# A change to a kernel

A Trainium2 kernel in raw Bass. Each change is traced through the code before it is run; then its result is given, and at the end why.

## The inputs

From the reference program:

~~~python
D_MODEL = 1024
BATCH = 1
SEQ = 512
DEPTH = 1
PLE_DIM = 256
D_MIX = D_MODEL
CONV_WIDTH = D_MIX // 2
CONV_HEADS = 8
POOL_WIDTH = D_MIX - CONV_WIDTH
POOL_WINDOWS = (2, 4, 8, 16)
POOL_GROUP = POOL_WIDTH // len(POOL_WINDOWS)
IN_PROJ_WIDTH = 3 * CONV_WIDTH + POOL_WIDTH
CONV_K = 3
PEER_HEADS = 8
PEER_QDIM = 256
PEER_HALF = PEER_QDIM // 2
N_KEYS = 128
N_EXPERTS = N_KEYS * N_KEYS
PEER_TOPK = 16
TOKEN_BLOCK = 128
EPS = 1e-6
DEPTH_2 = 2
CTX_LEN = 256
GRID_W = 64
N_MIXERS = 3
ROPE_BASE = 10000.0
BLOCK = 128
A_HEADS = 16
A_KV_HEADS = 4
A_GROUP = A_HEADS // A_KV_HEADS
A_HEAD_DIM = D_MODEL // A_HEADS
A_WIDTH = A_HEADS * A_HEAD_DIM
A_KV_WIDTH = A_KV_HEADS * A_HEAD_DIM
A_IN = 2 * A_WIDTH + 2 * A_KV_WIDTH
WINDOW = 128
B_HEADS = 16
B_NOPE = 64
B_ROPE = 32
B_V = 64
B_Q_LORA = D_MODEL // 2
B_KV_LORA = D_MODEL // 4
B_WIDTH = B_HEADS * B_V
B_IN = B_Q_LORA + B_KV_LORA + B_ROPE + B_WIDTH
C_INNER = 2 * D_MODEL
C_HEAD_DIM = 64
C_HEADS = C_INNER // C_HEAD_DIM
def setup_inputs(seed=0):
    out = dict(first_inputs(seed))
    for name, value in second_inputs(seed + 1).items():
        if name != "x":
            out[name + "_2"] = value
    return out
def setup_inputs(seed=0):
    import zlib
    import numpy as np
    out = dict(_drawn_inputs(seed))
    spreads = {}
    factors = {'g_ple': 7.696,
     'ctx_2': 3.675,
     'ada_b_2': 7.697,
     'norm_g_2': 8.0,
     'a_sink_2': 8.0,
     'b_q_norm_2': 8.0,
     'b_w_uq_2': 3.58,
     'b_kv_norm_2': 8.0}
    for name, (base, spread) in spreads.items():
        noise = np.random.default_rng([zlib.crc32(name.encode()), seed]).standard_normal(out[name].shape)
        drawn = base * np.exp(spread * noise) if base else spread * noise
        out[name] = __import__('jax').numpy.asarray(drawn.astype(out[name].dtype))
    for name, factor in factors.items():
        out[name] = (out[name] * factor).astype(out[name].dtype)
    return out
~~~

## The kernel

This version passes the check below. Parts that the changes do not touch are left out, as marked.

~~~python
import math
from collections import Counter
import numpy as np
import concourse.bass as bass
from concourse import mybir
from concourse.alu_op_type import AluOpType as ALU
F32 = mybir.dt.float32
F32R = mybir.dt.float32r
U32 = mybir.dt.uint32
AF = mybir.ActivationFunctionType
AX = mybir.AxisListType
P = 128
T = 512
NT = T // P
C = 256
TC = T + C
D = 1024
KC = D // P
# ... lines 19 to 28 left out
HID_RING, DOWN_RING, ROW_RING, ADA_RING = 4, 3, 4, 2
PICKED = P
N = T - PICKED
GROUP = 8
JOB_ROWS = [0, 0, 6, 10, 10, 10, 10, 10]
ROW_LAG = sum(JOB_ROWS) + 6
STAGE = 32
STAGES = N // STAGE
BLOCK = 8
QUAD = 4
# ... lines 39 to 44 left out
UNITS = dict(w_in=16, w_o=8, w_q=16, up=KEYS, down=KEYS, ple=8, a_k=2, a_v=2, a_gate=8, a_q=8, a_out=8,
# ... lines 46 to 49 left out
def columns(parts):
    at, out = 0, {}
    for name, n in parts.items():
        out[name] = (at, n)
        at += n
    return out, at
VEC, N_VEC = columns(VECTORS)
CON, N_CON = columns(CONSTANTS)
FIRST, N_UNITS = columns(UNITS)
def unit(name, n=0):
    return FIRST[name][0] + n
W_IN = [12, 13, 14, 15, 4, 8, 5, 9, 6, 10, 7, 11, 0, 1, 2, 3]
MIX_ORDER = [4, 5, 6, 7, 0, 1, 2, 3]
NORMS = {"mix": (KC, T, 0), "ffn": (KC, T, 4), "ple": (KC, T, 0), "a_ctx": (KC, C, 3), "a_x": (KC, T, 2),
         "final": (KC, T, 3), "b_ctx": (KC, C, 7), "b_x": (KC, T, 6), "b_ckv_x": (2, T, 4), "b_ckv_ctx": (2, C, 3),
# ... lines 65 to 70 stand in the diff
SQUARES += [(name, c) for name in ("b_ctx", "b_x") for c in (6, 7)]
SQUARES += [("b_ckv_x", 0), ("b_ckv_x", 1), ("b_ckv_ctx", 0), ("b_ckv_ctx", 1)] + [("b_cq", c) for c in range(4)]
SQUARES += [("out", c) for c in range(KC)]
SQUARE_RING = 3
LAG = 3
class Signals:
    def __init__(self, nc, known):
        self.nc, self.known = nc, known
        self.sems, self.count, self.value = {}, Counter(), {}
    def sem(self, name):
        if name not in self.sems:
            self.sems[name] = self.nc.alloc_semaphore(name)
        return self.sems[name]
    def tick(self, name, key, by=1):
        assert (name, key) not in self.value, (name, key)
        self.count[name] += by
        self.value[name, key] = self.count[name]
        return self.sem(name), by
    def at(self, name, key):
        value = self.known[name, key] if self.known else 1
        return self.sem(name), value
def write(nc, d, known):
    s = Signals(nc, known)
    tick, at = s.tick, s.at
    nc.alloc_sbuf_tensor("fence", [P, 92 * T], F32)
    arena = nc.alloc_sbuf_tensor_at("arena", [P, 92 * T], F32, offset=SBUF_AT)
    def area(first, *shape):
        flat = arena[:, first * T:first * T + math.prod(shape)]
# ... lines 99 to 103 left out
    def columns_at(first, n):
        return arena[:, first:first + n]
    def rounded(name, first, *shape):
        return nc.alloc_sbuf_tensor_at(name, [P, *shape], F32R, offset=SBUF_AT + first * T * 4)[
            tuple(slice(None) for _ in range(len(shape) + 1))]
    slots = [area(2 * i, KC, P) for i in range(RING)]
    h = area(16, KC, T)
    xn = area(24, KC, T)
    xh, xl = rounded("x_high", 48, KC, T), rounded("x_low", 56, KC, T)
    c_both = rounded("ctx_both", 24, KC, 2 * C)
    ch, cl = c_both[:, :, 0:C], c_both[:, :, C:2 * C]
    hh, hl = rounded("hidden_high", 38, DOWN_RING, N), rounded("hidden_low", 41, DOWN_RING, N)
    wh = [rounded(f"weights{i}_high", 64 + 4 * i, KC, P) for i in range(2)]
    wl = [rounded(f"weights{i}_low", 66 + 4 * i, KC, P) for i in range(2)]
    vec = nc.alloc_sbuf_tensor("vec", [P, N_VEC], F32)
    con = nc.alloc_sbuf_tensor("con", [P, N_CON], F32)
    ones = nc.alloc_sbuf_tensor("ones", [P, P], F32)
    eps = nc.alloc_sbuf_tensor("eps", [P, 2], F32)
    ada = nc.alloc_sbuf_tensor("ada", [P, 2, 3, KC, 2], F32)
    rstd = nc.alloc_sbuf_tensor("rstd", [P, T], F32)
    squares = [nc.alloc_sbuf_tensor(f"square{i}", [P, T], F32) for i in range(SQUARE_RING)]
    gathered = nc.alloc_sbuf_tensor("gathered", [P, T], F32)[:, :]
    fin_gain = nc.alloc_sbuf_tensor("fin_gain", [P, KC], F32)
    small = nc.alloc_sbuf_tensor("small", [P, 16, 8], F32)
    psum = nc.alloc_psum_tensor("psum", [P, 8 * T], F32)
    bank = [psum[:, b * T:(b + 1) * T] for b in range(8)]
    def V(name, col=0):
        first = VEC[name][0] + col
        return vec[:, first:first + 1]
    def K(name, rows=slice(0, P)):
        first, n = CON[name]
        return con[rows, first:first + n]
    z, up = area(32, 4, T), area(36, 4, T + 2 * PAD)
    win = [columns_at(first * T, T + 2 * PAD) for first in (41, 43)]
    pool_w, sub_keys, inv_count = area(80, 4, P), area(85, 16, KEYS), area(76, 4, T)
    pooled = area(72, 4, T)
    mix = area(24, KC, T)
# ... lines 141 to 169 left out
    rows = [area(first, D) for first in (14, 72, 74, 80)]
# ... lines 171 to 184 left out
    prob = [columns_at(first * T, 641) for first in (36, 38, 46, 90)]
# ... lines 186 to 198 left out
    wq_at = (slice(0, 96), slice(96, 224))
# ... lines 200 to 202 left out
    b_probt = [[area(first + 3 * half, TC // P, 2 * P) for half in range(2)] for first in (64, 10)]
    rope_rows = (slice(64, 96), slice(32, 64))
    head_rows = (slice(0, 96), slice(0, P))
# ... lines 206 to 208 left out
    sums = {name: gathered_2 if name in ("final", "b_ctx") else gathered for name in GATHERED}
    inverse = {name: rstd_2 if name in ("a_ctx", "final", "b_ctx", "b_ckv_ctx") else rstd for name in NORMS}
    def square(name, c):
        return squares[SQUARES.index((name, c)) % SQUARE_RING][:, 0:NORMS[name][1]]
    def square_read(name, c):
        if name in GATHERED and c < KC - 1:
            return "gathered", (name, max(c, 1))
        return "norm_sum", (name, c)
    norm_src = {"mix": h, "ffn": h, "ple": h, "final": h, "a_x": h, "b_x": h, "out": h, "a_ctx": ctx, "b_ctx": ctx,
                "b_cq": cq, "b_ckv_x": ckv[:, :, 0:T], "b_ckv_ctx": ckv[:, :, T:TC]}
    norm_dst = norm_src | {"mix": xn, "ffn": xn, "ple": xn, "out": xn, "a_ctx": hc, "b_ctx": hc}
    def normed_at(name, c):
        return xn_a[:, c % 4, :] if name in ("a_x", "b_x") else norm_dst[name][:, c, :]
    def gain_of(name, c):
        of = {"mix": "g_mix", "ffn": "g_ffn", "ple": "g_ple", "final": "g_final", "out": "final_g", "b_cq": "q_norm",
# ... lines 224 to 226 left out
        if name == "a_x":
# ... lines 228 to 230 left out
    def shift_of(name, c):
        if name in ("mix", "ffn", "ple"):
# ... lines 233 to 278 left out
        used += more
    FETCH_AT = {}
    for j in range(JOBS):
        for k, row in enumerate(ROWS_AT["job", j]):
            n = JOB_UNIT[j] + (k + 1) * (JOB_UNIT[j + 1] - JOB_UNIT[j]) // JOB_ROWS[j] + 1
            FETCH_AT.setdefault(min(n, UNDER_ROUTER), []).append(row)
    GELU_AT = {}
    for at_step, step in enumerate(ROW_STEPS):
        for j in ROWS_AT[step]:
            if ROWS[j][0] == "u" and ROWS[j][1] % GROUP == GROUP - 1:
                GELU_AT.setdefault(ROW_STEPS[at_step + 1], []).append(ROWS[j][1] // GROUP)
    def a_tiles(t):
        if t >= NT:
            return T, [4, 5]
        k0, k1 = max(0, t - 1), min(NT, t + 2)
# ... lines 294 to 312 stand in the diff
                PE.wait_ge(*at("low", (parts, k)))
            PE.matmul(bank[b], wh[w][:, k, :], xh[:, k, :], start=start, stop=False)
            PE.matmul(bank[b], wh[w][:, k, :], xl[:, k, :], start=False, stop=False)
            last = PE.matmul(bank[b], wl[w][:, k, :], xh[:, k, :], start=False, stop=stop)
            if stop:
                last.then_inc(*tick("unit", u))
        def on_x_pair(u, banks, parts):
            PE.wait_ge(*at("weights", u))
            for i in range(KC + LAG):
                if i < KC:
                    chunk(u, banks[0], i, parts, i == 0, i == KC - 1)
                if i == LAG:
                    PE.wait_ge(*at("weights", u + 1))
                if i >= LAG:
                    chunk(u + 1, banks[1], i - LAG, None, i == LAG, i == KC - 1 + LAG)
# ... lines 328 to 344 left out
            PE.wait_ge(*low_done(u))
            dense(u, b, xh, xl, T, m, parts, KC, ("unit", u), order)
        def on_context(u, b, m=P, parts=None):
            w = u % 2
            PE.wait_ge(*at("weights", u))
            for k in range(KC):
                if parts is not None:
                    PE.wait_ge(*at("low", (parts, k)))
                if k:
                    PE.matmul(bank[b][0:m, 0:C], wl[w][:, k, 0:m], ch[:, k, :], start=False, stop=False)
                last = PE.matmul(bank[b][0:m, :], wh[w][:, k, 0:m], c_both[:, k, :], start=k == 0, stop=k == KC - 1)
                if k == 0:
                    PE.matmul(bank[b][0:m, 0:C], wl[w][:, k, 0:m], ch[:, k, :], start=False, stop=False)
            last.then_inc(*tick("unit_ctx", u))
        def on_both(u, b, bc, m=P, parts=(None, None)):
# ... lines 360 to 365 stand in the diff
            if n < 2:
                continue
            if n >= 4:
                PE.wait_ge(*at(*taken(n - 4)))
            on_x(unit("w_in", n), n % 4)
            if n == 12:
                PE.wait_ge(*at("pool_w_loaded", 0))
                for g in range(4):
                    PE.wait_ge(*at("pooled", g))
                    PE.matmul(bank[4 + g], pool_w[:, g, :], pooled[:, g, :], start=True, stop=True).then_inc(
                        *tick("pool_sum", g))
        for n in range(8):
            if n < 4:
                PE.wait_ge(*at(*taken(12 + n)))
            else:
                PE.wait_ge(*at("mixed_in", n - 4))
# ... lines 382 to 387 stand in the diff
            if n < 4:
                PE.wait_ge(*at("mixed_in", 4 + n))
            else:
                PE.wait_ge(*at(("q_a", "q_v")[n % 2], n - 4))
            on_x(unit("w_q", n), n % 4)
        PE.wait_ge(*at("con_loaded", 0))
        PE.wait_ge(*at("sub_keys_loaded", 0))
        for half in range(2):
            for c in range(KC // 2):
                last = PE.transpose(bank[6 + half][0:PICKED, c * P:(c + 1) * P], xn[:, half * KC // 2 + c, 0:PICKED],
                                    K("ident"))
            last.then_inc(*tick("x_turned", half))
        def up_unit(i):
# ... lines 401 to 407 stand in the diff
        def keys_of(job):
            t, heads = job // 2, range(job % 2 * 4, job % 2 * 4 + 4)
            for i in range(2):
                if job == 0 and i == 0:
                    PE.wait_ge(*at("q_a", 14))
                    PE.wait_ge(*at("q_v", 15))
                elif job >= 2:
                    PE.wait_ge(*at("found", (job - 2, i)))
                for n, head in enumerate(heads):
                    last = PE.matmul(bank[job % 2 * 2 + i][:, n * KEYS:(n + 1) * KEYS],
                                     q[:, head * 2 + i, t * P:(t + 1) * P], sub_keys[:, head * 2 + i, :], start=True, stop=True)
                last.then_inc(*tick("keyed", (job, i)))
        for n in range(UNDER_ROUTER):
            up_unit(n)
            if n == 0:
# ... lines 423 to 460 left out
                last = PE.matmul(out, wl[w][:, n, :], hh[:, r, :], start=False, stop=e == KEYS - 1)
                if n == KC - 1:
                    last.then_inc(*tick("unit", u))
                if e == KEYS - 1:
                    if n == 0:
                        PE.wait_ge(*at("row_used", len(ROWS) - 1))
                    PE.matmul(bank[n][:, 0:PICKED], row_acc[:, n * P:(n + 1) * P], K("ident"), start=True,
                              stop=True).then_inc(*tick("summed_down", n))
        def embed(n):
            for k in range(2):
                last = PE.matmul(bank[4 + n % 4], ple_w[:, k, n, :], emb[:, k, :], start=k == 0, stop=k == 1)
            last.then_inc(*tick("embedded", n))
        norm_sums("ple")
        PE.wait_ge(*at("ple_loaded", 0))
        PE.wait_ge(*at("emb_loaded", 0))
# ... lines 476 to 481 stand in the diff
            on_x(unit("ple", n), n % 2)
            if n == 2:
                norm_sums("a_ctx")
            if n >= 4:
                PE.wait_ge(*at("ple_gated", n - 4))
                embed(n)
        def rope(key, dst, b, rows, rot):
# ... lines 489 to 509 stand in the diff
        on_context(unit("a_v", 0), 7)
        PE.wait_ge(*at("kt", 0))
        rope(("k", 0), kt[:, 0, :], 6, P, K("rot_a"))
        dense(unit("a_v", 0), 2, xh, xl, T, P, None, KC, ("unit", unit("a_v", 0)))
        PE.wait_ge(*at("rooted", "final"))
        on_context(unit("a_v", 1), 3)
        PE.wait_ge(*at("roped", ("k", 0)))
        PE.wait_ge(*at("kt", 1))
        rope(("k", 1), kt[:, 1, :], 6, P, K("rot_a"))
        PE.wait_ge(*at("kt_ctx", 1))
        dense(unit("a_v", 1), 0, xh, xl, T, P, None, KC, ("unit", unit("a_v", 1)))
        def v_turn(p):
            if p:
                PE.wait_ge(*at("vt", 0))
# ... lines 524 to 557 left out
        def a_scores(j):
            i, _, t = a_job(j)
            p = i % 2
            lo, tiles = a_tiles(t)
            both = [(SC[half], slice(64 * half, 64 * half + 64)) for half in range(2)]
# ... lines 563 to 571 left out
            if t < NT:
                first = tiles[0]
                for sc, rows in both:
                    PE.matmul(sc[:, lo:T], qr[i][rows, t * P:(t + 1) * P], kt[rows, p, first * P:(tiles[-3] + 1) * P],
# ... lines 576 to 587 left out
        def a_turn(j):
# ... lines 589 to 592 left out
            for half in range(2):
                PE.wait_ge(*at("normed", ("a", j + half)))
# ... lines 595 to 598 left out
        def turn(key, j, probs, n):
            PE.wait_ge(*at("normed", (key, j)))
# ... lines 601 to 605 left out
        def a_weigh(i, piece):
# ... lines 607 to 613 left out
            for half in range(2):
                kv = 2 * (i % 2) + half
                rows = slice(64 * half, 64 * half + 64)
# ... lines 617 to 633 left out
        for j in range(0, A_JOBS, 2):
            i, _, t = a_job(j)
# ... lines 636 to 642 left out
            a_weigh(7, piece)
        PE.wait_ge(*at("a_gated", (7, 1)))
        for n in range(6):
            if n >= 3:
                PE.wait_ge(*at("a_out", n - 3))
            elif n < 2:
                PE.wait_ge(*at("exped", ("a", A_JOBS - 2 + n)))
            else:
                PE.wait_ge(*at("prob_t", ("a", A_JOBS - 1)))
            on_both(unit("a_out", n), 2 * (n % 3), 2 * (n % 3) + 1, parts=("a_go_x", "a_go_ctx") if n == 0 else (None, None))
        PE.wait_ge(*at("a_out", 3))
        on_context(unit("a_out", 6), 1)
        PE.wait_ge(*at("a_out", 4))
        on_context(unit("a_out", 7), 3)
        for k in range(KC):
# ... lines 658 to 669 stand in the diff
        for n in range(4):
            if n >= 2:
                PE.wait_ge(*at("ckv_ctx", n - 2))
            on_x(unit("b_q", n), B_BANKS[n])
            if n == 0:
                PE.wait_ge(*at("kr_x", 1))
                PE.wait_ge(*at("ckv", 1))
                rope(("kr", 0), kh[0][:, 0, :], 0, 96, K("rot_b", slice(0, 96))[:, 0:96])
                norm_sums("b_ckv_x")
            elif n == 1:
                PE.wait_ge(*at("kr_ctx", 1))
                norm_sums("b_ckv_ctx")
        for n in range(KC):
            if n < 4:
                PE.wait_ge(*at("cq", n))
            elif n == 4:
                PE.wait_ge(*at("roped", ("kr", 1)))
            else:
                PE.wait_ge(*at("rooted", ("b_ckv_x", "b_ckv_ctx", "b_cq")[n - 5]))
# ... lines 689 to 692 left out
        PE.wait_ge(*at("normed", ("b_ckv_ctx", 1)))
# ... lines 694 to 703 left out
        def project(pair, step):
            w = pair % 2
            if step == 0:
# ... lines 707 to 709 left out
                else:
                    PE.wait_ge(*at("vp", 9))
                    PE.wait_ge(*at("normed", ("b_cq", 3)))
# ... lines 713 to 769 left out
            if pair < 7 and j % 8 < 6:
                project(pair + 1, j % 8)
            if j >= 4:
                for piece in range(sum(B_PIECES[:j % 4]), sum(B_PIECES[:j % 4 + 1])):
                    b_weigh((j - 4) // 8, (j - 4) // 4 % 2, piece)
        for piece in range(6):
            b_weigh(7, 1, piece)
        for n in range(KC):
            b = 2 * (n % 4)
            if n >= 4:
                PE.wait_ge(*at("b_out", n - 4))
            elif n == 0:
                PE.wait_ge(*at("exped", ("b", B_JOBS - 1)))
                PE.wait_ge(*at("prob_t", ("b", B_JOBS - 1)))
            elif n == 3:
# ... lines 785 to 790 stand in the diff
            if u >= N_UNITS:
                return
            ACT.wait_ge(*at(f"slot{u % RING}_loaded", u))
            if u >= 2:
                ACT.wait_ge(*at("unit", u - 2))
            ACT.activation(wh[u % 2], slots[u % RING], AF.Copy).then_inc(*tick("weights_high", u))
        def square_chunk(name, c):
            at_ring = SQUARES.index((name, c))
            if at_ring >= SQUARE_RING:
                ACT.wait_ge(*at(*square_read(*SQUARES[at_ring - SQUARE_RING])))
            scale = {"a_x": V("g_final", c), "final": EPS ** 0.5}.get(name, 1.0)
            ACT.activation(square(name, c), norm_src[name][:, c, :], AF.Square, scale=scale).then_inc(
                *tick("squared", (name, c)))
        def root(name):
            chunks, width, b = NORMS[name]
# ... lines 806 to 811 stand in the diff
            for c in range(NORMS[name][0]):
                high = norm_parts(name)[0][:, c, :]
                ACT.wait_ge(*at("normed", (name, c)))
                if shift_of(name, c) is None:
                    ACT.activation(high, normed_at(name, c), AF.Copy).then_inc(*tick("high", (name, c)))
                else:
                    ACT.activation(high, normed_at(name, c), AF.Identity, bias=shift_of(name, c)).then_inc(
                        *tick("high", (name, c)))
        def load_root_table():
            ACT.activation(small[:, 0, 0:1], eps[:, 0:1], AF.Sqrt)
        def high_part(name, k, src, high):
            ACT.activation(high, src, AF.Copy).then_inc(*tick("high", (name, k)))
        load_root_table()
        for c in range(KC):
            ACT.wait_ge(*at(f"x{c // 2}_loaded", 0))
            square_chunk("mix", c)
# ... lines 828 to 830 left out
        root("mix")
        highs("mix")
        for n in range(16):
# ... lines 834 to 843 left out
            if n % 2 == 0 and 6 <= n <= 12:
                c = (n - 6) // 2
                ACT.wait_ge(*at("z", c))
                ACT.activation(mix[:, c, :], z[:, c, :], AF.Copy, scale=V("conv_w", 4 + c)).then_inc(*tick("conv0", c))
        for g in range(4):
            ACT.wait_ge(*at("pool_sum", g))
            ACT.activation(mix[:, 4 + g, :], bank[4 + g], AF.Copy, scale=V("pool_scale", g)).then_inc(
                *tick("pool_scaled", 3 - g))
        ACT.wait_ge(*at("unit", unit("w_in", 15)))
        for c in MIX_ORDER:
            ACT.wait_ge(*(at("convolved", c) if c < 4 else at("pool_scaled", 7 - c)))
            high_part("mixer", c, mix[:, c, :], xh[:, c, :])
        load_root_table()
        for n in range(8):
            high_weights(unit("w_o", n) + 1)
            if n:
                ACT.wait_ge(*at("mixed_in", n - 1))
                square_chunk("ffn", n - 1)
        ACT.wait_ge(*at("con_loaded", 0))
        ACT.wait_ge(*at("mixed_in", 7))
        square_chunk("ffn", 7)
        high_weights(unit("w_q", 1))
        root("ffn")
        highs("ffn")
# ... lines 868 to 874 left out
        def one_hots(i):
# ... lines 876 to 884 left out
            ACT.activation(group, group, AF.Relu, bias=ones[:, 0:1], scale=-1.0).then_inc(*tick("hot1_odd", i))
# ... lines 886 to 906 left out
        def gelu_rows(step):
            for g in GELU_AT.get(step, []):
                part = row_act[:, g * GROUP:(g + 1) * GROUP]
                ACT.wait_ge(*at("row_used", ROWS.index(("u", (g + 1) * GROUP - 1))))
                ACT.activation(part, part, AF.Gelu_apprx_tanh).then_inc(*tick("row_act", g))
# ... lines 912 to 937 left out
        for n in range(1, KEYS - UNDER_ROUTER):
# ... lines 939 to 942 left out
            if n in (KEYS - UNDER_ROUTER - 5, KEYS - UNDER_ROUTER - 3):
                for part in (0, 1):
                    ACT.wait_ge(*at(f"g_out{part}", STAGES - 2 + part))
# ... lines 946 to 962 left out
        for c in range(KC):
            ACT.wait_ge(*at("peer_added", c))
            square_chunk("ple", c)
        high_weights(unit("ple", 1))
        root("ple")
        highs("ple")
        def square_final(c):
            ACT.wait_ge(*at("ple_added", c))
            square_chunk("a_x", c)
            square_chunk("final", c)
        for n in range(KC):
            u = unit("ple", n)
# ... lines 975 to 995 left out
        root("a_x")
        root("final")
        highs("a_x")
# ... lines 999 to 1045 left out
        def a_turn(j):
# ... lines 1047 to 1054 left out
            if near:
                first = tiles[0] * 2 * P + (t + 1) * P
                where = local[:, first:first + near * 2 * P].rearrange("p (n c) -> p n c", c=2 * P)[:, :, 0:P]
# ... lines 1058 to 1079 left out
        for n in range(6):
            high_weights(unit("a_out", n) + 1)
            if n:
                ACT.wait_ge(*at("a_out", n - 1))
                square_chunk("b_ctx", n - 1)
                square_chunk("b_x", n - 1)
        high_weights(unit("a_out", 7))
        ACT.wait_ge(*at("a_out", 5))
        square_chunk("b_ctx", 5)
        square_chunk("b_x", 5)
        for c in (6, 7):
            ACT.wait_ge(*at("a_ctx_out", c))
            square_chunk("b_ctx", c)
        root("b_ctx")
        highs("b_ctx")
        ACT.wait_ge(*at("a_out", 6))
        square_chunk("b_x", 6)
        high_weights(unit("b_kv"))
        ACT.wait_ge(*at("a_out", 7))
        square_chunk("b_x", 7)
        high_weights(unit("b_kv", 1))
        root("b_x")
        highs("b_x")
# ... lines 1103 to 1129 left out
        for n in range(KC):
# ... lines 1131 to 1139 left out
            if n == 0:
                ACT.wait_ge(*at("cq", 3))
                square_chunk("b_cq", 3)
                ACT.wait_ge(*at("normed", ("b_ckv_x", 1)))
# ... lines 1144 to 1148 left out
        def project(pair, step):
            k, q = kh[pair % 2], qh[pair % 2]
            if step < 2:
                cols, n = (slice(0, T), T) if step == 0 else (slice(T, TC), C)
# ... lines 1153 to 1186 left out
        load_root_table()
        for n in range(KC):
            high_weights(unit("b_out", n) + 1)
            if n:
                ACT.wait_ge(*at("b_out", n - 1))
                square_chunk("out", n - 1)
        ACT.wait_ge(*at("b_out", 7))
        square_chunk("out", 7)
        root("out")
    def vector(DVE):
        DVE.wait_ge(*at("vec_loaded", 0))
        def low_weights(u):
            if u >= N_UNITS:
                return
            DVE.wait_ge(*at("weights_high", u))
# ... lines 1202 to 1214 stand in the diff
                high, low = (x[:, c, :] for x in norm_parts(name))
                shift = shift_of(name, c)
                DVE.wait_ge(*at("high", (name, c)))
                DVE.scalar_tensor_tensor(low, normed_at(name, c), 0.0 if shift is None else shift, high.bitcast(F32),
                                         ALU.add, ALU.subtract).then_inc(*tick("low", (name, c)))
            invert(name)
            chunks = NORMS[name][0]
            for c in range(chunks):
                normalise_chunk(name, c)
                if name in SPLIT_NORMS and c:
                    low_part(c - 1)
            if name in SPLIT_NORMS:
                low_part(chunks - 1)
        def low_part(name, k, src, high, low):
            DVE.wait_ge(*at("high", (name, k)))
# ... lines 1230 to 1233 left out
        def modulate(u):
            for j in ADA_AT[u]:
                DVE.wait_ge(*at(f"ada{j % ADA_RING}_in", j))
                for i in range(2):
                    if j and i == 0:
                        DVE.wait_ge(*at("ada_used", (j - 1, 0)))
                    DVE.scalar_tensor_tensor(ada_w[j % ADA_RING] if i else spent, ada_w[j % ADA_RING], 1.0,
                                             cond[:, i, :], ALU.mult, ALU.mult,
# ... lines 1242 to 1245 left out
        norm("mix")
        DVE.wait_ge(*at("cond", 0))
        for n in range(16):
# ... lines 1249 to 1255 left out
            elif n % 2 and n < 12:
# ... lines 1257 to 1259 left out
                DVE.tensor_tensor(z[:, c, :], bank[n % 4], z[:, c, :], ALU.mult).then_inc(*tick(*taken(n)))
            elif n >= 8 and n % 2 == 0:
                c = (n - 8) // 2
                y = mix[:, c, :]
                DVE.wait_ge(*at("conv0", c))
                step(("conv1", c), DVE.scalar_tensor_tensor(y[:, 1:T], z[:, c, 0:T - 1], V("conv_w", c), y[:, 1:T],
                                                            ALU.mult, ALU.add))
                DVE.scalar_tensor_tensor(y[:, 0:T - 1], z[:, c, 1:T], V("conv_w", 8 + c), y[:, 0:T - 1],
                                         ALU.mult, ALU.add).then_inc(*tick("conv2", c))
            if n >= 12:
# ... lines 1270 to 1272 left out
                DVE.tensor_tensor(mix[:, c, :], bank[n % 4], mix[:, c, :], ALU.mult).then_inc(*tick(*taken(n)))
        for c in MIX_ORDER:
            if c >= 4:
                DVE.wait_ge(*at("pool_scaled", 7 - c))
            low_part("mixer", c, mix[:, c, :], xh[:, c, :], xl[:, c, :])
# ... lines 1278 to 1286 left out
        norm("ffn")
# ... lines 1288 to 1295 left out
        def finish_gates(job):
            t, cols = job // 2, slice(job % 2 * 64, job % 2 * 64 + 64)
# ... lines 1298 to 1301 left out
            DVE.tensor_tensor(gate[:, t, cols].rearrange("p (n k) -> p n k", k=TOPK), e,
                              tot.rearrange("p (t o) -> p t o", o=1).to_broadcast([P, NT, TOPK]), ALU.mult).then_inc(
                                  *tick("gated", job))
            DVE.wait_ge(*at("gated", job))
        def route(job):
            tile, cols = job // 2, slice(job % 2 * 64, job % 2 * 64 + 64)
# ... lines 1308 to 1336 left out
            for t in range(NT):
                last = DVE.tensor_tensor(
                    cand[:, t, :].rearrange("p (a b) -> p a b", a=TOPK),
                    val[:, 0, t, :].rearrange("p (a o) -> p a o", o=1).to_broadcast([P, TOPK, TOPK]),
                    val[:, 1, t, :].rearrange("p (o b) -> p o b", o=1).to_broadcast([P, TOPK, TOPK]), ALU.add)
# ... lines 1342 to 1356 left out
            DVE.tensor_tensor(ex[job % 2], top, top[:, :, 0:1].to_broadcast([P, NT, TOPK]), ALU.subtract).then_inc(
# ... lines 1358 to 1362 left out
            iota16 = iota[:, 0:TOPK].rearrange("p (o a) -> p o a", o=1).to_broadcast([P, NT * TOPK, TOPK])
            for i in range(2):
                place = abf[:, i, :, :].rearrange("p t (k o) -> p (t k) o", o=1).to_broadcast([P, NT * TOPK, TOPK])
                step(("eq", job, i), DVE.tensor_tensor(eq, iota16, place, ALU.is_equal))
                for t in range(NT):
                    e = eq[:, t * TOPK:(t + 1) * TOPK, :]
                    last = DVE.tensor_tensor(
                        e, e, indf[:, i, t, :].rearrange("p (o a) -> p o a", o=1).to_broadcast([P, TOPK, TOPK]), ALU.mult)
# ... lines 1371 to 1374 left out
        def use_row(j):
            table, entry = ROWS[j]
            one = rows[j % ROW_RING]
            DVE.wait_ge(*at(f"row{j % ROW_RING}_in", j))
            if table == "u":
                if entry == 0:
                    DVE.wait_ge(*at("x_rows", 1))
                DVE.scalar_tensor_tensor(one, one, 1.0, x_rows, ALU.mult, ALU.mult,
                                         accum_out=row_act[:, entry:entry + 1]).then_inc(*tick("row_used", j))
                return
            group = slice(entry, entry + GROUP)
            if entry % GROUP == 0:
# ... lines 1387 to 1389 left out
                DVE.tensor_tensor(row_w[:, group], row_act[:, group], gate[:, 0, group], ALU.mult).then_inc(
# ... lines 1391 to 1393 left out
            if entry == 0:
                DVE.tensor_scalar(row_acc, one, weight_of, None, ALU.mult).then_inc(*tick("row_used", j))
            else:
                DVE.wait_ge(*at("row_used", ROWS.index(("v", entry - 1))))
                DVE.scalar_tensor_tensor(row_acc, one, weight_of, row_acc, ALU.mult, ALU.add).then_inc(
                    *tick("row_used", j))
        for job in range(JOBS):
            route(job)
            if job == 1:
                step("choice", DVE.scalar_tensor_tensor(choice_f, idx[0][:, 0, :], float(KEYS), idx[1][:, 0, :],
                                                        ALU.mult, ALU.add))
                DVE.tensor_copy(chosen.bitcast(U32), choice_f).then_inc(*tick("chosen", 0))
        finish_gates(JOBS - 1)
        keys = iota.rearrange("p (o k) -> p o k", o=1).to_broadcast([P, QUAD, KEYS])
        def one_hots(i):
            b = i % 4
            first = PICKED + i * QUAD
            if i >= 4:
                DVE.wait_ge(*at("scattered", i - 4))
            if i % 2 == 0:
                wide = entry[1][:, first:first + QUAD].rearrange("p (j o) -> p j o", o=1).to_broadcast([P, QUAD, KEYS])
                DVE.tensor_tensor(hot1[:, b * QUAD:(b + 1) * QUAD, :], keys, wide, ALU.is_equal).then_inc(
                    *tick("hot1_even", i))
            for j in range(QUAD):
                t = first + j
                last = DVE.tensor_scalar(hot0[:, b * QUAD + j, :], iota, entry[0][:, t:t + 1], entry[2][:, t:t + 1],
                                         ALU.is_equal, ALU.mult)
# ... lines 1421 to 1428 left out
        def weigh_hidden(e):
            one = hidden[:, e % HID_RING, :].rearrange("p (s t) -> p s t", t=STAGE)
# ... lines 1431 to 1434 left out
            DVE.tensor_tensor(one, one, gates, ALU.mult).then_inc(*tick("weighted", e))
# ... lines 1436 to 1455 left out
        step("biased", DVE.tensor_tensor(biased, biased, ada_b.rearrange("p (a o) -> p a o", o=1).to_broadcast([P, 48, 2]),
                                         ALU.add))
        ng = vec[:, VEC["norm_g"][0]:VEC["norm_g"][0] + 16].rearrange("p (l c) -> p l c", c=KC)
        for j in range(2):
            for layer in range(2):
                gain = ada[:, layer, 1, :, j]
                DVE.scalar_tensor_tensor(gain, gain, 1.0, ng[:, layer, :], ALU.add, ALU.mult).then_inc(
                    *tick("gains", (j, layer)))
        DVE.wait_ge(*at("gains", (0, 0)))
        first = VEC["g_final"][0]
        step("fin_gain", DVE.tensor_tensor(fin_gain[:, :], ada[:, 0, 1, :, 0], vec[:, first:first + KC], ALU.mult))
        sinks = vec[:, VEC["sink"][0]:VEC["sink"][0] + 16]
        DVE.wait_ge(*at("peer_added", 7))
        low_weights(unit("ple", 1))
        norm("ple")
        for n in range(KC):
            if n:
                low_weights(unit("ple", n) + 1)
            DVE.wait_ge(*at("sigmoid", n))
            DVE.wait_ge(*at("embedded", n))
            DVE.tensor_tensor(sig[n % 2], sig[n % 2], bank[4 + n % 4], ALU.mult).then_inc(*tick("ple_gated", n))
# ... lines 1477 to 1482 left out
        norm("a_x")
        def rope(key, dst, b, rows, cos, sin, rotated=None):
            DVE.wait_ge(*at("rotated", rotated or key))
            DVE.tensor_tensor(tmp[rows, 0:T], bank[b][rows, 0:T], sin, ALU.mult).then_inc(*tick("rope_sin", key))
            step(("rope_cos", key), DVE.tensor_tensor(dst[rows, 0:T], dst[rows, 0:T], cos, ALU.mult))
            DVE.tensor_tensor(dst[rows, 0:T], dst[rows, 0:T], tmp[rows, 0:T], ALU.add).then_inc(*tick("roped", key))
            DVE.wait_ge(*at("roped", key))
        def context_sum(u, b, dst, rows=slice(0, P)):
            DVE.wait_ge(*at("unit_ctx", u))
            return DVE.tensor_reduce(dst, bank[b][rows, :].rearrange("p (a c) -> p c a", a=2), AX.X, ALU.add)
        def a_rope(key, dst, b):
            rope(key, dst, b, slice(0, P), K("cos_a"), K("sin_a"))
# ... lines 1495 to 1503 left out
        invert("final")
        for n in range(KC):
            u = unit("a_gate", n)
            low_weights(u + 1)
            normalise_chunk("final", n)
            context_sum(u, 2 * (n % 4) + 1, a_go[:, n, T:TC]).then_inc(*tick("a_gate_ctx", n))
        for i in range(8):
# ... lines 1511 to 1516 left out
            DVE.tensor_scalar(qr[i][:, T:TC], qr[i][:, T:TC], A_SCALE, None, ALU.mult).then_inc(*tick("qr_ctx", i))
# ... lines 1518 to 1525 left out
        def normalise(key, j, probs, n):
            pr, sm = probs[j % len(probs)], small[:, j % 16, :]
            DVE.wait_ge(*at("exped", (key, j)))
            step(("inverse", key, j), DVE.reciprocal(sm[:, 3:4], sm[:, 2:3]))
            DVE.tensor_scalar(pr[:, 0:n], pr[:, 0:n], sm[:, 3:4], None, ALU.mult).then_inc(*tick("normed", (key, j)))
# ... lines 1531 to 1536 left out
        def a_gates(i, part):
            chunk = (i % 2) * 4 + i // 2
            where, n = (slice(0, T), T) if part == 0 else (slice(T, TC), C)
            go = a_go[:, chunk, where]
            DVE.wait_ge(*at("weighed", ("a", i, part)))
            DVE.tensor_tensor(go, bank[6][:, 0:n], go, ALU.mult).then_inc(*tick("a_gated", (i, part)))
        a_maxima(0)
        a_maxima(1)
        for j in range(0, A_JOBS, 2):
            i, _, t = a_job(j)
# ... lines 1547 to 1563 left out
        def context_out(n, b):
            gain = ada[:, 0, 2, n, 1:2]
            DVE.wait_ge(*at("unit_ctx", unit("a_out", n)))
            step(("a_ctx_out", n), DVE.scalar_tensor_tensor(ctx[:, n, :], bank[b][:, 0:C], gain, ctx[:, n, :],
                                                            ALU.mult, ALU.add))
            DVE.scalar_tensor_tensor(ctx[:, n, :], bank[b][:, C:2 * C], gain, ctx[:, n, :],
                                     ALU.mult, ALU.add).then_inc(*tick("a_ctx_out", n))
        def x_out(n, b):
            DVE.wait_ge(*at("unit", unit("a_out", n)))
            DVE.scalar_tensor_tensor(h[:, n, :], bank[b], ada[:, 0, 2, n, 0:1], h[:, n, :], ALU.mult, ALU.add).then_inc(
# ... lines 1574 to 1582 left out
        norm("b_ctx")
# ... lines 1584 to 1588 left out
        norm("b_x")
# ... lines 1590 to 1594 left out
        for i in range(2):
            context_sum(u, 3, kh[0][0:96, i, T:TC], slice(0, 96)).then_inc(*tick("kr_ctx", i))
# ... lines 1597 to 1619 left out
        def b_gates(pair):
            gx = b_go[:, pair, 0:T]
            DVE.wait_ge(*at("weighed", ("b", pair, 1)))
            DVE.tensor_tensor(gx, bank[6], gx, ALU.mult).then_inc(*tick("b_gated", pair))
# ... lines 1624 to 1636 left out
            if j + 2 < B_JOBS:
                b_maxima(j + 2)
        b_gates(7)
        low_weights(unit("b_out"))
        DVE.wait_ge(*at("b_gated", 7))
        for k in range(KC):
            low_part("b_go", k, b_go[:, k, :], xh[:, k, :], xl[:, k, :])
        for n in range(KC):
            b, u = 2 * (n % 4), unit("b_out", n)
            low_weights(u + 1)
            DVE.wait_ge(*at("unit", u))
            DVE.scalar_tensor_tensor(h[:, n, :], bank[b], ada[:, 1, 2, n, 0:1], h[:, n, :], ALU.mult, ALU.add).then_inc(
                *tick("b_out", n))
        DVE.wait_ge(*at("b_out", 7))
        norm("out")
    def gpsimd(POOL):
        POOL.memset(ones[:, :], 1.0)
        POOL.memset(eps[:, 1:2], EPS * EPS)
        POOL.memset(eps[:, 0:1], EPS).then_inc(*tick("filled", "eps"))
        def gather(name, c):
            total = sums[name][:, 0:NORMS[name][1]]
            if c == 0:
                return
            if c == 1:
                POOL.wait_ge(*at("squared", (name, 0)))
            else:
                POOL.wait_ge(*at("gathered", (name, c - 1)))
            POOL.wait_ge(*at("squared", (name, c)))
            POOL.tensor_tensor(total, square(name, 0) if c == 1 else total, square(name, c), ALU.add).then_inc(
                *tick("gathered", (name, c)))
        POOL.memset(up[:, :, 0:PAD], 0.0)
        POOL.memset(up[:, :, PAD + T:T + 2 * PAD], 0.0).then_inc(*tick("filled", "up"))
        POOL.wait_ge(*at("filled", "up"))
        POOL.wait_ge(*at("inv_count_loaded", 0))
        for g, w in enumerate(POOL_WINDOWS):
            POOL.wait_ge(*at(*taken(g)))
            src, span, have = up[:, g, :], 1, T + 2 * PAD
            while span < w:
                dst = win[int(math.log2(span)) % 2]
                have -= span
                POOL.tensor_tensor(dst[:, 0:have], src[:, 0:have], src[:, span:span + have], ALU.add).then_inc(
                    *tick("window", (g, span)))
                POOL.wait_ge(*at("window", (g, span)))
                src, span = dst, 2 * span
            lo = PAD - w // 2
            POOL.tensor_tensor(pooled[:, g, :], src[:, lo:lo + T], inv_count[:, g, :], ALU.mult).then_inc(
                *tick("window", (g, "mean")))
            POOL.wait_ge(*at("window", (g, "mean")))
            POOL.tensor_tensor(pooled[:, g, :], pooled[:, g, :], up[:, g, PAD:PAD + T], ALU.subtract).then_inc(
                *tick("pooled", g))
        for c in range(KC - 1):
            gather("ffn", c)
        def fetch_row(j):
            if j >= len(ROWS):
                return
            if j >= ROW_RING:
                POOL.wait_ge(*at("row_used", j - ROW_RING))
            table, entry = ROWS[j]
            POOL.indirect_dma_start(rows[j % ROW_RING], None, d[f"{table}_rows"], bass.IndirectOffsetOnAxis(
                ap=chosen[:, entry:entry + 1].bitcast(U32), axis=0)).then_inc(*tick(f"row{j % ROW_RING}_in", j, 16))
        for i in range(UNDER_ROUTER + 1):
            u = unit("up", i) + 1
            POOL.wait_ge(*at("weights_high", u))
            POOL.tensor_tensor(wl[u % 2], slots[u % RING], wh[u % 2].bitcast(F32), ALU.subtract).then_inc(
                *tick("weights_pool", u))
            if i == JOB_UNIT[2] + 1:
                POOL.wait_ge(*at("chosen", 0))
# ... lines 1704 to 1710 left out
        for c in range(KC - 1):
            gather("a_x", c)
            gather("final", c)
        for c in range(6):
            gather("b_ctx", c)
            gather("b_x", c)
        gather("b_ctx", 6)
        gather("b_x", 6)
        for c in range(KC - 1):
            gather("out", c)
    def sync(SP):
        def load_unit(u):
            if RING <= u < N_UNITS:
                SP.wait_ge(*low_done(u - RING))
            if unit("down") <= u < unit("ple"):
# ... lines 1726 to 1769 left out
        for n in range(1, KEYS - UNDER_ROUTER):
            store_hidden(UNDER_ROUTER + n)
            for part in range(STAGES):
                last = (part + 1) * (STAGE // QUAD) - 1
                if quads_before(n - 1) <= last < quads_before(n):
                    SP.wait_ge(*at("staged", last))
                    load(f"g_out{part % 2}", part, d["G"][part, :, :, :], stage[part % 2])
            if n == KEYS - UNDER_ROUTER - LAST_UPS + 2:
                for part in (0, 1):
                    SP.wait_ge(*at(f"g_out{part}", STAGES - 2 + part))
# ... lines 1780 to 1789 left out
        for u in range(unit("ple") + RING + 1, unit("a_k") + RING + 1):
            load_unit(u)
        for u in range(unit("a_k") + RING + 1, unit("b_gate", 7) + RING + 1):
            load_unit(u)
            if u == unit("b_gate") + RING:
                SP.wait_ge(*at("normed", ("b_ckv_ctx", 1)))
# ... lines 1796 to 1802 left out
        for i in range(4):
            SP.wait_ge(*at("normed", ("out", 2 * i + 1)))
# ... lines 1805 to 1834 left out
    def put(name, value, row=0):
        at = CON[name][0]
# ... lines 1837 to 1849 left out
    for row in (32, 64):
# ... lines 1851 to 1855 left out
def kernel(**inputs):
# ... lines 1857 to 1908 left out
    def build(known):
# ... lines 1910 to 1912 left out
        d["hidden"] = nc.dram_tensor("hidden", (KEYS, P, N), F32, kind="Internal").ap()
        d["out"] = nc.dram_tensor("out_h", (P, KC, T), F32, kind="ExternalOutput").ap()
        return nc, write(nc, d, known)
    _, known = build(None)
    nc, _ = build(known)
# ... lines 1918 to 1920 left out
~~~

## The check

Each version is built for the chip and then run in the instruction-level simulator with its race detector on. The run must end, and the outputs must be finite and agree with the reference within bounds. A version can fail by a data race, a semaphore race, a deadlock, NaN or inf, wrong values, a read of memory that it has not written, or a refusal by the build. The simulator fills memory that was never written with NaN and refuses most reads of bytes that still belong to an earlier tile.

## Change 1, to the kernel above

~~~diff
--- before.py
+++ after.py
@@ -65,6 +65,7 @@
          "b_cq": (4, T, 2), "out": (KC, T, 1)}
 SPLIT_NORMS = ("mix", "ffn", "ple", "a_x", "a_ctx", "b_x", "b_ctx")
 GATHERED = ("ffn", "a_x", "final", "b_x", "b_ctx", "out")
+SPREAD = {"mix": 4, "ffn": 4, "ple": 2, "a_x": 2, "b_x": 6, "b_ctx": 7, "out": 1}
 SQUARES = [(name, c) for name in ("mix", "ffn", "ple", "a_ctx") for c in range(KC)]
 SQUARES += [(name, c) for c in range(KC) for name in ("a_x", "final")]
 SQUARES += [(name, c) for c in range(6) for name in ("b_ctx", "b_x")]
@@ -294,19 +295,34 @@
         return T - (k1 - k0) * P, list(range(k0, k1)) + [4, 5]
     def tensor(PE):
         PE.wait_ge(*at("filled", "eps"))
+        def sum_up(name, what, start, stop):
+            width, b = NORMS[name][1:]
+            if name not in SPREAD:
+                return PE.matmul(bank[b][:, 0:width], ones[:, :], what, start=start, stop=stop)
+            part = width // 4
+            for g in range(4):
+                last = PE.matmul(bank[b][32 * g:32 * g + 32, 0:part], ones[:, 0:32], what[:, g * part:(g + 1) * part],
+                                 start=start, stop=stop)
+            return last
         def norm_sums(name):
-            chunks, width, b = NORMS[name]
+            chunks = NORMS[name][0]
             for c in range(chunks):
                 PE.wait_ge(*at("squared", (name, c)))
-                PE.matmul(bank[b][:, 0:width], ones[:, :], square(name, c), start=c == 0,
-                          stop=c == chunks - 1).then_inc(*tick("norm_sum", (name, c)))
+                sum_up(name, square(name, c), c == 0, c == chunks - 1).then_inc(*tick("norm_sum", (name, c)))
         def gathered_sums(name):
-            chunks, width, b = NORMS[name]
+            chunks, width, _ = NORMS[name]
             PE.wait_ge(*at("gathered", (name, chunks - 2)))
-            PE.matmul(bank[b][:, 0:width], ones[:, :], sums[name][:, 0:width], start=True, stop=False)
+            sum_up(name, sums[name][:, 0:width], True, False)
             PE.wait_ge(*at("squared", (name, chunks - 1)))
-            PE.matmul(bank[b][:, 0:width], ones[:, :], square(name, chunks - 1), start=False, stop=True).then_inc(
-                *tick("norm_sum", (name, chunks - 1)))
+            sum_up(name, square(name, chunks - 1), False, True).then_inc(*tick("norm_sum", (name, chunks - 1)))
+        def spread(name):
+            part = NORMS[name][1] // 4
+            PE.wait_ge(*at("rstd", name))
+            for g in range(4):
+                one = slice(32 * g, 32 * g + 1)
+                last = PE.matmul(bank[SPREAD[name]][:, g * part:(g + 1) * part], ones[one, :], inverse[name][one, 0:part],
+                                 start=True, stop=True)
+            last.then_inc(*tick("spread", name))
         def chunk(u, b, k, parts, start, stop):
             w = u % 2
             if parts is not None:
@@ -360,6 +376,7 @@
             on_context(u, bc, m, parts[1])
             dense(u, b, xh, xl, T, m, parts[0], KC, ("unit", u))
         norm_sums("mix")
+        spread("mix")
         for n in range(16):
             if n == 0:
                 on_x_pair(unit("w_in"), (0, 1), "mix")
@@ -382,6 +399,7 @@
             on_x(unit("w_o", n), n % 4, parts="mixer" if n == 0 else None, order=MIX_ORDER)
         PE.wait_ge(*at("pool_scaled", 0))
         gathered_sums("ffn")
+        spread("ffn")
         PE.wait_ge(*at("mixed_in", 5))
         on_x_pair(unit("w_q"), (0, 1), "ffn")
         for n in range(2, 16):
@@ -401,7 +419,7 @@
             if i >= 4:
                 PE.wait_ge(*at("gelued", i - 4))
             elif i == 0:
-                PE.wait_ge(*at("rooted", "ffn"))
+                PE.wait_ge(*at("normed", ("ffn", KC - 1)))
             elif i >= 2:
                 PE.wait_ge(*at("x_rows", i - 2))
             on_rest(unit("up", i), 4 + i % 4)
@@ -476,6 +494,7 @@
         PE.wait_ge(*at("peer_added", 7))
         for n in range(4):
             embed(n)
+        spread("ple")
         on_x_pair(unit("ple"), (0, 1), "ple")
         for n in range(2, KC):
             PE.wait_ge(*at("sigmoid", n - 2))
@@ -489,21 +508,19 @@
             PE.matmul(bank[b][0:rows, 0:T], rot, dst[0:rows, 0:T], start=True, stop=True).then_inc(
                 *tick("rotated", key))
         on_context(unit("a_k"), 0, parts="a_ctx")
-        (_, _, b), (_, _, bf) = NORMS["a_x"], NORMS["final"]
         PE.wait_ge(*at("gathered", ("a_x", KC - 2)))
-        PE.matmul(bank[b], ones[:, :], sums["a_x"], start=True, stop=False)
+        sum_up("a_x", sums["a_x"], True, False)
         PE.wait_ge(*at("gathered", ("final", KC - 2)))
-        PE.matmul(bank[b], ones[:, :], sums["final"], start=False, stop=False)
-        PE.matmul(bank[bf], ones[:, :], sums["final"], start=True, stop=False)
+        sum_up("a_x", sums["final"], False, False)
+        sum_up("final", sums["final"], True, False)
         PE.wait_ge(*at("squared", ("a_x", KC - 1)))
-        PE.matmul(bank[b], ones[:, :], square("a_x", KC - 1), start=False, stop=False)
+        sum_up("a_x", square("a_x", KC - 1), False, False)
         PE.wait_ge(*at("squared", ("final", KC - 1)))
-        PE.matmul(bank[b], ones[:, :], square("final", KC - 1), start=False, stop=True).then_inc(
-            *tick("norm_sum", ("a_x", KC - 1)))
-        PE.matmul(bank[bf], ones[:, :], square("final", KC - 1), start=False, stop=True).then_inc(
-            *tick("norm_sum", ("final", KC - 1)))
+        sum_up("a_x", square("final", KC - 1), False, True).then_inc(*tick("norm_sum", ("a_x", KC - 1)))
+        sum_up("final", square("final", KC - 1), False, True).then_inc(*tick("norm_sum", ("final", KC - 1)))
         PE.wait_ge(*at("ple_gated", 4))
         on_context(unit("a_k", 1), 4)
+        spread("a_x")
         PE.wait_ge(*at("sigmoid", 7))
         PE.wait_ge(*at("ple_gated", 7))
         on_x_pair(unit("a_k"), (1, 5), "a_x")
@@ -658,12 +675,14 @@
             if k == KC // 2:
                 gathered_sums("b_ctx")
             chunk(unit("a_out", 6), 0, k, None, k == 0, k == KC - 1)
+        spread("b_ctx")
         for k in range(KC):
             chunk(unit("a_out", 7), 2, k, None, k == 0, k == KC - 1)
         on_context(unit("b_kv"), 1, parts="b_ctx")
         gathered_sums("b_x")
         PE.wait_ge(*at("a_out", 5))
         on_context(unit("b_kv", 1), 5)
+        spread("b_x")
         PE.wait_ge(*at("a_out", 7))
         on_x_pair(unit("b_kv"), (0, 4), "b_x")
         on_both(unit("b_kr"), 2, 3, m=96)
@@ -785,6 +804,7 @@
                 PE.wait_ge(*at("b_gated", 7))
             on_x(unit("b_out", n), b, parts="b_go" if n == 0 else None)
         gathered_sums("out")
+        spread("out")
     def scalar(ACT):
         ACT.wait_ge(*at("filled", "eps"))
         def high_weights(u):
@@ -806,6 +826,8 @@
             ACT.wait_ge(*at("norm_sum", (name, chunks - 1)))
             bias = eps[:, 1:2] if name == "a_x" else eps[:, 0:1]
             scale = 1.0 / (EPS * chunks * P) if name == "final" else 1.0 / (chunks * P)
+            if name in SPREAD:
+                width //= 4
             ACT.activation(inverse[name][:, 0:width], bank[b][:, 0:width], AF.Sqrt, bias=bias, scale=scale).then_inc(
                 *tick("rooted", name))
         def highs(name):
@@ -1202,13 +1224,18 @@
             DVE.tensor_tensor(wl[u % 2], slots[u % RING], wh[u % 2].bitcast(F32), ALU.subtract).then_inc(
                 *tick("weights", u))
         def invert(name):
-            one = inverse[name][:, 0:NORMS[name][1]]
+            width = NORMS[name][1]
+            one = inverse[name][:, 0:width // 4 if name in SPREAD else width]
             DVE.wait_ge(*at("rooted", name))
             DVE.reciprocal(one, one).then_inc(*tick("rstd", name))
-            DVE.wait_ge(*at("rstd", name))
+            if name in SPREAD:
+                DVE.wait_ge(*at("spread", name))
+            else:
+                DVE.wait_ge(*at("rstd", name))
         def normalise_chunk(name, c):
+            by = bank[SPREAD[name]] if name in SPREAD else inverse[name]
             DVE.scalar_tensor_tensor(normed_at(name, c), norm_src[name][:, c, :], gain_of(name, c),
-                                     inverse[name][:, 0:NORMS[name][1]], ALU.mult, ALU.mult).then_inc(
+                                     by[:, 0:NORMS[name][1]], ALU.mult, ALU.mult).then_inc(
                                          *tick("normed", (name, c)))
         def norm(name):
             def low_part(c):
~~~

### Trace

1. Hunks in order.
- `SPREAD`: seven norms get a PSUM bank (mix 4, ffn 4, ple 2, a_x 2, b_x 6, b_ctx 7, out 1).
- `sum_up`, `norm_sums`, `gathered_sums`: the ones-matmul becomes four, with outputs `bank[b][32g:32g+32, 0:part]`.
- `spread`: four K=1 matmuls from `ones` and `inverse` into one bank. It adds a new semaphore "spread" and a PE wait on "rstd".
- `spread` calls follow the sums of mix, ffn, ple, a_x, b_ctx, b_x and out. The a_x/final sums are rewritten with `sum_up`.
- `up_unit(0)` waits on `("normed", ("ffn", 7))` instead of "rooted".
- `root` and `invert` work on `width // 4` columns. `invert` waits on "spread", and `normalise_chunk` reads PSUM.

2. Sum shapes for mix: width 512, part 128. For g=3, the stationary operand `ones[:, 0:32]` is [128,32], the moving operand is `what[:, 384:512]`, and the output is partitions 96-127, columns 0-127. Output starts of 0/32/64/96 are the legal column tiles. For b_ctx, part is 64 and g=3 reads columns 192-255 of a 256-wide square, which is in bounds.

3. Do the four `start=True` matmuls clear each other's partial sums? The Trainium skill states that the first matmul of a group clears written-bits over the bank and the 32-partition quadrants it writes. Each g owns one quadrant, so at c=0 each clears only its own, and c=1..7 accumulate there. Different column tiles may also share a bank on disjoint partitions. The sums therefore hold, including a_x, where start is on `sums["a_x"]` and stop on `square("final", 7)`.

4. Does `root` read anything unwritten? It reads `bank[b][:, 0:part]` on all 128 partitions, and the four quadrants cover exactly that. `inverse[name][32g.., 0:part]` then holds tokens g*part onward. The reciprocal uses the same width. The semaphore tick sits on the g=3 matmul, and matmuls complete in program order, so the square ring's reuse is still guarded.

5. `spread("mix")`: for g=0..3, `ones[32g:32g+1, :]` is K=1, M=128, and the moving row is `inverse[32g, 0:128]`. The output is `bank[4][:, 128g:128g+128]`. Operand starts at 0/32/64/96 are legal. Values: partition 32g holds the root for tokens 128g.., and 1 times it is broadcast to every partition, so columns 0-511 come out in token order. Each start clears bits but not data, and no later matmul accumulates in this bank before a fresh start.

6. Which tiles of the array do those four use? K=1 at partition 32g selects row group g, so these are four different row tiles. All four outputs cover partitions 0-127 of the same bank. Nothing stands between them: the loop has one `PE.wait_ge(*at("rstd", name))` before it and one `then_inc` after the last. Are they ordered simply by the PE queue? Issue and completion are in program order, but matmuls on distinct row groups run concurrently, with starts about 4 ns apart. At N=128, each streams for over 50 ns, so g=1 is writing bank 4 while g=0 still is.

7. Do disjoint columns save it? The Trainium skill's PSUM page says that different row tiles cannot access one bank at the same time, that software must synchronise them, and that two such writes into one bank and quadrant raise the collision error from 4 fp32 columns up. The unit is bank by quadrant, not address. Here there are 128 columns (64 for b_ctx), in all four quadrants. No line closes this. By contrast, `both = [(SC[half], slice(64 * half, ...))]` in `a_scores` pairs each row half with its own `SC` entry.

8. Is bank 4 otherwise free for mix? `pool_sum` writes bank 4 at n=12, after `on_x_pair(..., "mix")` waited on low(mix, 0..7), which follows the normalise reads. For ffn, sums and spread share bank 4. `spread` waits on rstd, which follows rooted, so the root read is over. `up_unit(0)` writes bank 4 and now waits on normed(ffn, 7), which covers the new PSUM reader.

9. ple, bank 2: the down sums there are released by `peer_added` 7, waited on before `embed`. The next writer is the a_x sum, after `on_x_pair(unit("ple"))` waited on every low chunk. For a_x, the next use of bank 2 is `dense(unit("a_v", 0), 2, ...)`, after the a_x pair consumed all low parts. Bank 1 for out is not among b_out's banks 0, 2, 4, 6.

10. Deadlock? PE waits on rstd; DVE ticks rstd and then waits on spread, so the pair itself has no cycle. For b_ctx, `spread` precedes unit a_out 7. A cycle would need `x_out(7)` before `norm("b_ctx")`, and those DVE lines are left out. ACT's `highs("b_ctx")` comes before its waits on a_out 6 and 7, which fits the harmless order. For a_x and b_x, `on_context` of the second unit precedes `spread`; where DVE makes those low weights is also left out. No finding rests on these.

11. Operand rules for `normalise_chunk`: it takes one PSUM tensor, `by[:, 0:width]`, one SBUF tensor and a pointer scalar, so only one tensor input comes from PSUM. fp32 reads are aligned. Reuse of `rstd`: the next ACT root into it follows normalised chunks of the earlier norm, and DVE's spread wait puts those after PE's reads. "spread" has PE as its only incrementer.

12. Forecast: arithmetic, bank lifetimes and waits appear sound. The unclosed place is step 6, where four row tiles write one bank back to back. It is met first at `spread("mix")` and repeats in all seven norms. The expected failure is a PSUM bank conflict. The doubt is whether the check models conflicts between row tiles of one engine; if it does not, the version would pass on the printed lines.

Verdict before the run: it fails with a data race (chance of passing: 42 in 100).

### Result

The version failed with a data race.

~~~text
PsumBankConflict: PSUM bank conflict (core 0): PE WRITE(psum) and the earlier PE WRITE(psum) both use PSUM bank 4, partitions 0-31, and nothing orders them: the earlier instruction is PE instruction #33 and engine PE is only synchronized with PE instructions through #32. PSUM collision: two Tensor Engine matmuls from different row tiles (stationary operands at SBUF partitions 0 and 32, tiling mode 32x128) write the same PSUM bank quadrant (partitions 0-127 and 0-127) without ordering. The PE array runs different row tiles of one tiling mode concurrently; on trn2 this is NRT error 1004 (PSUM_COLLISION) at 4 or more fp32 columns per matmul and silently wrong sums at 1-2 columns.
Prior Instruction I-1606 :  PE Matmult wait:S[rstd]>=1 out=[dt.float32@psum_set+2048:[[4096, 128], [1, 128]]] in=[dt.float32@rstd_set:[[512, 1], [1, 128]], dt.float32@ones_set:[[128, 1], [1, 128]]] start_tensor_calc=True stop_tensor_calc=True tile_size=(32, 128) tile_position=(0, 0) 
Current Instruction I-1607 :  PE Matmult out=[dt.float32@psum_set+2176:[[4096, 128], [1, 128]]] in=[dt.float32@rstd_set+16384:[[512, 1], [1, 128]], dt.float32@ones_set+4096:[[128, 1], [1, 128]]] start_tensor_calc=True stop_tensor_calc=True tile_size=(32, 128) tile_position=(32, 0) 
~~~

## Trying a fix

Steps 6 and 7 found this fault: PE instructions I-1606 and I-1607 are g=0 and g=1 of `spread("mix")`, row tiles 0 and 32, both in bank 4. A repair must complete each of the four matmuls before the next starts; the shared helper mends all seven norms.

~~~diff
--- before.py
+++ after.py
@@ -321,7 +321,8 @@
             for g in range(4):
                 one = slice(32 * g, 32 * g + 1)
-                last = PE.matmul(bank[SPREAD[name]][:, g * part:(g + 1) * part], ones[one, :], inverse[name][one, 0:part],
-                                 start=True, stop=True)
-            last.then_inc(*tick("spread", name))
+                if g:
+                    PE.wait_ge(*at("spread", (name, g - 1)))
+                PE.matmul(bank[SPREAD[name]][:, g * part:(g + 1) * part], ones[one, :], inverse[name][one, 0:part],
+                          start=True, stop=True).then_inc(*tick("spread", (name, g)))
         def chunk(u, b, k, parts, start, stop):
             w = u % 2
@@ -1230,5 +1231,5 @@
             DVE.reciprocal(one, one).then_inc(*tick("rstd", name))
             if name in SPREAD:
-                DVE.wait_ge(*at("spread", name))
+                DVE.wait_ge(*at("spread", (name, 3)))
             else:
                 DVE.wait_ge(*at("rstd", name))
~~~

Each matmul now increments "spread" on completion and the next waits for that count, so no two row tiles are in flight on the bank. The vector engine waits for the fourth count. All increments come from PE in order, and the new waits look only backwards, so they add no cycle. A deadlock at a later `spread`, resting on left-out vector lines, could still have been hidden by the first message; that is the main doubt. Chance of passing: 82 in 100.

The patched version passed the check.

The run confirms that the three waits in the `spread` loop order the row tiles in all seven norms, and that no deadlock was hidden behind the first message, a doubt that rested on left-out lines; the patched version was not run on a chip. The patch cures the fault. It gives up the overlap of the four small matmuls in each norm, and the narrow root and reciprocal stay. The words "A repair must complete each of the four matmuls before the next starts" are too strict: that holds for row tiles that write one bank and quadrant, and a repair could also give the row tiles different banks.

## Why change 1 failed

The deciding rule is on the PSUM page of the Trainium skill: different row tiles may not access one bank at the same time, software must synchronise them, and the conflict unit is bank by quadrant. Before the change, these sums used `ones[:, :]` over all 128 partitions, a single row tile, and `normalise_chunk` read `inverse[name]` from SBUF. The fault is real on trn2: the page measures error 1004 at 4 or more columns, and here there are 64 or 128.

The trace in hindsight. The forecast of a failure was right, though it gave passing 42 in 100. Steps 6 and 7 decided it and hold. Step 10 left a gap, which it names: the DVE lines before `norm("b_ctx")` and those that make the low weights for a_x and b_x are left out. The result settles the doubt in step 12: the checker does model row-tile conflicts. The pass of the patched version settles the deadlock doubt in the check, since its `spread` calls keep their places.

To carry over. When a change issues matmuls of one tiling mode whose stationary operands start at different 32-partition groups, check that no two write the same PSUM bank and quadrant unless a wait or an explicit drain holds the later one until the earlier one's completion; disjoint columns and queue order do not separate row tiles.
